# A change to a kernel

A Trainium2 kernel in Tile. Each change is traced through the code before it is run; then its result is given, and at the end why.

## The inputs

From the reference program:

~~~python
D_MODEL = 2048
BATCH = 1
SEQ = 256
DEPTH = 1
PLE_DIM = 256
D_FF = 5632
DIFF_HEADS = 8
DIFF_HEAD_DIM = 64
DIFF_V_DIM = 2 * DIFF_HEAD_DIM
DIFF_WIDTH = DIFF_HEADS * 2 * DIFF_HEAD_DIM
HGRN_HEADS = 8
HGRN_K = 128
HGRN_V = 128
HGRN_WIDTH = HGRN_HEADS * HGRN_K
HGRN_CHUNK = 64
Q_BLOCK = 128
REL_BUCKETS = 32
REL_MAX_DIST = 128
N_IN = 3 * DIFF_WIDTH + 4 * HGRN_WIDTH + 2 * D_MODEL
EPS = 1e-6
kernel_name = "hybrid_diffattn_hgrn2_macaron_block"
_drawn_inputs = setup_inputs
def setup_inputs(seed: int = 0) -> dict:
    key = jax.random.key(seed)
    ks = jax.random.split(key, 32)
    def nrm(k, shape, scale):
        return jax.random.normal(k, shape, jnp.float32) * scale
    def gain(k, shape):
        return 1.0 + 0.1 * jax.random.normal(k, shape, jnp.float32)
    L = DEPTH
    return {
        'x': nrm(ks[0], (BATCH, SEQ, D_MODEL), 1.0),
        'p': nrm(ks[1], (L, BATCH, SEQ, PLE_DIM), 1.0),
        'ffn1_norm': gain(ks[2], (L, D_MODEL)),
        'ffn1_w_gate': nrm(ks[3], (L, D_MODEL, D_FF), D_MODEL ** -0.5),
        'ffn1_w_up': nrm(ks[4], (L, D_MODEL, D_FF), D_MODEL ** -0.5),
        'ffn1_w_down': nrm(ks[5], (L, D_FF, D_MODEL), D_FF ** -0.5),
        'mix_norm': gain(ks[6], (L, D_MODEL)),
        'w_in': nrm(ks[7], (L, D_MODEL, N_IN), D_MODEL ** -0.5),
        'q_norm': gain(ks[8], (L, DIFF_HEAD_DIM)),
        'k_norm': gain(ks[9], (L, DIFF_HEAD_DIM)),
        'lambda_q1': nrm(ks[10], (L, DIFF_HEAD_DIM), 0.1),
        'lambda_k1': nrm(ks[11], (L, DIFF_HEAD_DIM), 0.1),
        'lambda_q2': nrm(ks[12], (L, DIFF_HEAD_DIM), 0.1),
        'lambda_k2': nrm(ks[13], (L, DIFF_HEAD_DIM), 0.1),
        'diff_subln': gain(ks[14], (L, DIFF_V_DIM)),
        'rel_bias': nrm(ks[15], (REL_BUCKETS, DIFF_HEADS), 0.5),
        'hgrn_lb_logits': nrm(ks[16], (L + 1, HGRN_WIDTH), 0.5),
        'hgrn_norm': gain(ks[17], (L, HGRN_V)),
        'w_branch_a': nrm(ks[18], (L, DIFF_WIDTH, D_MODEL), DIFF_WIDTH ** -0.5),
        'w_branch_b': nrm(ks[19], (L, HGRN_WIDTH, D_MODEL), HGRN_WIDTH ** -0.5),
        'w_out': nrm(ks[20], (L, D_MODEL, D_MODEL), D_MODEL ** -0.5),
        'ffn2_norm': gain(ks[21], (L, D_MODEL)),
        'ffn2_w_gate': nrm(ks[22], (L, D_MODEL, D_FF), D_MODEL ** -0.5),
        'ffn2_w_up': nrm(ks[23], (L, D_MODEL, D_FF), D_MODEL ** -0.5),
        'ffn2_w_down': nrm(ks[24], (L, D_FF, D_MODEL), D_FF ** -0.5),
        'ple_gate_norm': gain(ks[25], (L, D_MODEL)),
        'w_ple_gate': nrm(ks[26], (L, D_MODEL, D_MODEL), D_MODEL ** -0.5),
        'w_ple_proj': nrm(ks[27], (L, PLE_DIM, D_MODEL), PLE_DIM ** -0.5),
        'ple_post_norm': gain(ks[28], (L, D_MODEL)),
    }
def setup_inputs(seed=0):
    import zlib
    import numpy as np
    out = dict(_drawn_inputs(seed))
    spreads = {}
    factors = {'lambda_q1': 200.0,
     'hgrn_lb_logits': 3.654,
     'ple_gate_norm': 3.434,
     'lambda_q2': 60.696,
     'lambda_k2': 26.336}
    for name, (base, spread) in spreads.items():
        noise = np.random.default_rng([zlib.crc32(name.encode()), seed]).standard_normal(out[name].shape)
        drawn = base * np.exp(spread * noise) if base else spread * noise
        out[name] = __import__('jax').numpy.asarray(drawn.astype(out[name].dtype))
    for name, factor in factors.items():
        out[name] = (out[name] * factor).astype(out[name].dtype)
    return out
~~~

## The kernel

This version passes the check below.

~~~python
import math
from contextlib import ExitStack
import numpy as np
import concourse.bass as bass
import concourse.tile as tile
from concourse import mybir
from concourse._compat import with_exitstack
F32 = mybir.dt.float32
F32R = mybir.dt.float32r
BF16 = mybir.dt.bfloat16
I32 = mybir.dt.int32
AF = mybir.ActivationFunctionType
ALU = mybir.AluOpType
AX = mybir.AxisListType
PSUM = bass.MemoryType.PSUM
DRAM = bass.MemoryType.DRAM
P = 128
SEQ = 256
NT = SEQ // P
D = 2048
KD = D // P
DFF = 5632
NH = 8
HD = 64
VD = 128
PLE = 256
NB = 512
HALF = NB // 2
EPS = 1e-6
BUCKETS = 32
MAX_DIST = 128
NEG = -1e30
LAMBDA_INIT = 0.8 - 0.6 * math.exp(-0.3 * 0)
TOEP = 384
LEVELS = [1, 2, 4, 8, 16, 32, 64]
G_FFN1, G_MIX, G_FFN2, G_PLE = range(4)
S_Q, S_K, S_SUB, S_HG = range(4)
AHEAD = 3
WARM = 12
@with_exitstack
def block_kernel(ctx: ExitStack, tc: tile.TileContext, a: dict, out: bass.AP):
    nc = tc.nc
    ctx.enter_context(tc.manual_schedule())
    base = ctx.enter_context(tc.tile_pool(name="base", bufs=1))
    wp = ctx.enter_context(tc.tile_pool(name="wp", bufs=4))
    psA = ctx.enter_context(tc.tile_pool(name="psA", bufs=4, space=PSUM))
    psT = ctx.enter_context(tc.tile_pool(name="psT", bufs=2, space=PSUM))
    psM = ctx.enter_context(tc.tile_pool(name="psM", bufs=2, space=PSUM))
    dr = ctx.enter_context(tc.tile_pool(name="dr", bufs=1, space=DRAM))
    uid = [0]
    def T(pool, shape, tag, dt=F32, **kw):
        uid[0] += 1
        return pool.tile(shape, dt, tag=tag, name=f"{tag}_{uid[0]}", **kw)
    def tcol(tt):
        return slice(tt * P, (tt + 1) * P)
    def ccol(c):
        return slice(c * NB, (c + 1) * NB)
    plan = []
    def add(w, chunks, groups):
        plan.extend((w, c, g) for c in chunks for g in range(groups))
    KG, FG, HG = KD // 2, DFF // P // 2, NH // 2
    MIX = ["q0", "k0", "v0", "q1", "k1", "v1", "i0", "i1", "a0", "f0", "o0", "f1", "o1", "g0", "g1", "a1", "a2", "a3"]
    FIRST = {"q": 0, "k": 2, "v": 4, "o": 6, "f": 8, "i": 10, "g": 12, "a": 14, "b": 18}
    add("gu1", range(DFF // HALF), KG)
    add("down1", range(D // NB), FG)
    for m in MIX:
        add("w_in", [FIRST[m[0]] + int(m[1])], KG)
    add("w_a", range(4), HG)
    for c in range(4):
        add("w_in", [FIRST["b"] + c], KG)
        add("w_b", [c], HG)
    add("w_out", range(4), KG)
    add("gu2", range(DFF // HALF), KG)
    add("down2", range(D // NB), FG)
    add("w_pg", [0], KG)
    add("w_pp", range(4), 1)
    add("w_pg", range(1, 4), KG)
    at = [0]
    ready = {}
    before_prep = {}
    def prep(n):
        if n >= len(plan):
            return
        if n in before_prep:
            before_prep[n]()
        w, c, g = plan[n]
        raw = T(wp, [P, 2, NB], "raw")
        wh = T(wp, [P, 2, NB], "wh", F32R)
        wl = T(wp, [P, 2, NB], "wl", F32R)
        parts = [slice(0, 1), slice(1, 2)] if n == 0 else [slice(0, 2)]
        for ks in parts:
            nc.sync.dma_start(raw[:, ks, :], a[w][c, g][:, ks, :])
        for ks in parts:
            nc.scalar.copy(wh[:, ks, :], raw[:, ks, :])
            nc.vector.tensor_tensor(wl[:, ks, :], raw[:, ks, :], wh[:, ks, :].bitcast(F32), op=ALU.subtract)
        ready[n] = (wh, wl)
    tasks = []
    owed = [False]
    def spawn(task):
        alive = next(task, "end") != "end"
        if owed[0]:
            advance()
        if alive:
            tasks.append(task)
    def advance():
        owed[0] = False
        for t in list(tasks):
            if next(t, "end") == "end":
                tasks.remove(t)
    def drain():
        while tasks:
            advance()
    def product(w, c, groups, act, tail=False):
        AH, AL = act
        acc = [T(psA, [P, NB], "acc") for _ in range(NT)]
        last = 2 * groups - 1
        def mms(n, tt, g):
            wh, wl = ready[n]
            for k2 in range(2):
                kt = 2 * g + k2
                hi, lo = AH[:, kt, tcol(tt)], AL[:, kt, tcol(tt)]
                nc.tensor.matmul(acc[tt], hi, wh[:, k2, :], start=(kt == 0), stop=False)
                nc.tensor.matmul(acc[tt], hi, wl[:, k2, :], start=False, stop=False)
                nc.tensor.matmul(acc[tt], lo, wh[:, k2, :], start=False, stop=(kt == last))
        held = 3 if tail else 0
        for g in range(groups - held):
            n = at[0]
            assert plan[n] == (w, c, g), (plan[n], w, c, g)
            if owed[0]:
                advance()
            prep(n + AHEAD)
            for tt in range(NT):
                mms(n, tt, g)
            del ready[n]
            at[0] += 1
            owed[0] = True
            if g < groups - 1:
                advance()
        for tt in range(NT if held else 0):
            for i in range(held):
                mms(at[0] + i, tt, groups - held + i)
            if tt == 0:
                yield acc
        at[0] += held
        yield acc
    def run(w, c, groups, act):
        return next(product(w, c, groups, act))
    def split(H, L, src, gain=None):
        if gain is None:
            nc.scalar.copy(H, src)
            nc.vector.tensor_tensor(L, src, H.bitcast(F32), op=ALU.subtract)
        else:
            nc.scalar.activation(H, src, AF.Copy, scale=gain)
            nc.vector.scalar_tensor_tensor(L, src, gain, H.bitcast(F32), op0=ALU.mult, op1=ALU.subtract)
    def inv_rms(ss, n, count, tag):
        m = T(base, [P, n], tag + "m", bufs=2)
        nc.vector.tensor_scalar(m, ss, 1.0 / count, EPS, op0=ALU.mult, op1=ALU.add)
        r = T(base, [P, n], tag + "r", bufs=4)
        nc.gpsimd.tensor_tensor(r, m, neghalf[:, :n], op=ALU.pow)
        return r
    def row_rms(ss4):
        ss = T(base, [P, NT], "ss", bufs=2)
        nc.vector.tensor_reduce(ss, ss4, axis=AX.X, op=ALU.add)
        return inv_rms(ss, NT, D, "row")
    def square_sum(dst, src):
        junk = T(base, [P, NB], "junk", bufs=2)
        nc.scalar.activation(junk, src, AF.Square, accum_out=dst)
    def two_k_tiles(src_of, H, L, kt, gain=None):
        tp = T(psT, [P, 2, SEQ], "tp")
        for i in range(2):
            for tt in range(NT):
                nc.tensor.transpose(tp[:, i, tcol(tt)], src_of(tt, kt + i), ident)
        if gain is None:
            split(H[:, kt : kt + 2, :], L[:, kt : kt + 2, :], tp)
        else:
            for i in range(2):
                split(H[:, kt + i, :], L[:, kt + i, :], tp[:, i, :], gain[:, kt + i : kt + i + 1])
    def four_transposes(src):
        tp = T(psT, [P, 4, P], "tp")
        for i in range(4):
            nc.tensor.transpose(tp[:, i, :], src[:, i * P : (i + 1) * P], ident)
        return tp
    def new_act():
        return T(base, [P, KD, SEQ], "AH", F32R), T(base, [P, KD, SEQ], "AL", F32R)
    def new_ss4():
        return T(base, [P, NT, 4], "ss4", bufs=2)
    def residual(acc, c, scale, ss4, act, gain, done=None):
        for tt in range(NT):
            nc.vector.scalar_tensor_tensor(
                x[:, tt, ccol(c)], acc[tt], scale, x[:, tt, ccol(c)], op0=ALU.mult, op1=ALU.add
            )
            square_sum(ss4[:, tt, c : c + 1], x[:, tt, ccol(c)])
        yield
        for k in (0, 2):
            two_k_tiles(lambda tt, kt: x[:, tt, kt * P : (kt + 1) * P], act[0], act[1], 4 * c + k, gain)
            if k == 0:
                yield
        if done is not None:
            done(row_rms(ss4))
    rs = [None]
    def set_rs(r):
        rs[0] = r
    def ffn(gu, down, act, gain_next):
        with tc.tile_pool(name=gu, bufs=1) as fp:
            hH = T(fp, [P, DFF // P, SEQ], "hH", F32R)
            hL = T(fp, [P, DFF // P, SEQ], "hL", F32R)
            def hidden(acc, c):
                while rs[0] is None:
                    yield
                h = []
                for tt in range(NT):
                    s = T(fp, [P, HALF], "s", bufs=2)
                    nc.scalar.activation(s, acc[tt][:, :HALF], AF.Silu, scale=rs[0][:, tt : tt + 1])
                    h.append(T(fp, [P, HALF], "h", bufs=4))
                    nc.vector.scalar_tensor_tensor(
                        h[tt], acc[tt][:, HALF:], rs[0][:, tt : tt + 1], s, op0=ALU.mult, op1=ALU.mult
                    )
                yield
                two_k_tiles(lambda tt, kt: h[tt][:, (kt - 2 * c) * P : (kt - 2 * c + 1) * P], hH, hL, 2 * c)
            for c in range(DFF // HALF):
                acc = run(gu, c, KG, act)
                spawn(hidden(acc, c))
            nact = new_act()
            ss4 = new_ss4()
            for c in range(D // NB):
                acc = run(down, c, FG, (hH, hL))
                spawn(residual(acc, c, 0.5, ss4, nact, gain_next, set_rs if c == 3 else None))
        return nact
    gains = T(base, [P, 4, KD], "gains")
    nc.scalar.dma_start(gains, a["gains"])
    neghalf = T(base, [P, 16], "neghalf")
    nc.vector.memset(neghalf, -0.5)
    warm = T(base, [P, NB], "warm", BF16)
    nc.vector.memset(warm, 0.0)
    spin = T(psM, [P, NB], "ms")
    for _ in range(WARM):
        nc.tensor.matmul(spin, warm[:, :P], warm, start=True, stop=True)
    nc.scalar.activation(T(base, [P, 1], "one"), neghalf[:, 0:1], AF.Silu)
    small = T(base, [P, 4], "small")
    ident = T(base, [P, P], "ident")
    x = T(base, [P, NT, D], "x")
    act = new_act()
    ss4 = new_ss4()
    def load_xT(g):
        xT = T(base, [P, 2, SEQ], "junk", bufs=2)
        nc.sync.dma_start(xT, a["xT"][:, 2 * g : 2 * g + 2, :])
        for i in range(2):
            kt = 2 * g + i
            split(act[0][:, kt, :], act[1][:, kt, :], xT[:, i, :], gains[:, G_FFN1, kt : kt + 1])
    def load_x(i):
        tt, half = divmod(i, 2)
        cols = slice(half * D // 2, (half + 1) * D // 2)
        nc.sync.dma_start(x[:, tt, cols], a["x"][tcol(tt), cols])
    for g in range(KG):
        before_prep[g] = lambda g=g: load_xT(g)
    for i in range(4):
        before_prep[KG - 1 + i] = lambda i=i, f=before_prep.get(KG - 1 + i): (f and f(), load_x(i))
    for n in range(AHEAD):
        prep(n)
    nc.scalar.dma_start(ident, a["ident"])
    nc.scalar.dma_start(small, a["small"])
    def first_sums():
        for i in range(KG - 2):
            yield
        for tt in range(NT):
            for c in range(4):
                square_sum(ss4[:, tt, c : c + 1], x[:, tt, ccol(c)])
                if c % 2:
                    yield
        set_rs(row_rms(ss4))
    spawn(first_sums())
    act = ffn("gu1", "down1", act, gains[:, G_MIX])
    mid = ctx.enter_context(ExitStack())
    mp = mid.enter_context(tc.tile_pool(name="mid", bufs=1))
    GA = T(mp, [P, NT, D], "GA")
    V = T(mp, [P, NT, NH * VD], "V")
    yaH = T(mp, [P, NH, SEQ], "yaH", F32R)
    yaL = T(mp, [P, NH, SEQ], "yaL", F32R)
    gsub = T(mp, [P, 1], "gsub")
    nc.vector.tensor_scalar(gsub, small[:, S_SUB : S_SUB + 1], 1.0 - LAMBDA_INIT, None, op0=ALU.mult)
    def mix(m):
        return run("w_in", FIRST[m[0]] + int(m[1]), KG, act)
    def rcol(tt):
        return rs[0][:, tt : tt + 1]
    def spread(r, groups, width):
        return r.rearrange("p (g o) -> p g o", o=1).to_broadcast([P, groups, width])
    def copy_scaled(acc, dst, c):
        for tt in range(NT):
            nc.scalar.activation(dst[:, tt, ccol(c)], acc[tt], AF.Copy, scale=rcol(tt))
        yield
    def gate(acc, dst, c):
        for tt in range(NT):
            nc.scalar.activation(dst[:, tt, ccol(c)], acc[tt], AF.Sigmoid, scale=rcol(tt))
        yield
    def branch_input(y, H, L, gain):
        for k in range(0, NH, 2):
            tp = T(psT, [P, 2, SEQ], "tp")
            for i in range(2):
                for tt in range(NT):
                    nc.tensor.transpose(tp[:, i, tcol(tt)], y[:, tt, (k + i) * P : (k + i + 1) * P], ident)
            split(H[:, k : k + 2, :], L[:, k : k + 2, :], tp, gain)
            yield
    with tc.tile_pool(name="att", bufs=1) as ap:
        qT = T(ap, [P, NH, SEQ], "qT")
        kT = T(ap, [P, NH, SEQ], "kT")
        dv = T(ap, [P, NT, NH * VD], "dv")
        bias = T(ap, [P, NH, SEQ], "bias")
        neglam = T(ap, [P, 1], "neglam")
        def make_bias():
            relb = T(ap, [BUCKETS + 1, NH], "relb")
            hot = T(ap, [BUCKETS + 1, TOEP], "hot")
            flip = T(ap, [P, P], "flip")
            nc.gpsimd.dma_start(relb[:BUCKETS, :], a["rel_bias"])
            nc.vector.memset(relb[BUCKETS : BUCKETS + 1, :], 1.0)
            nc.gpsimd.dma_start(hot, a["onehot"])
            nc.gpsimd.dma_start(flip, a["flip"])
            lamt = T(ap, [P, 4, HD], "lamt")
            nc.gpsimd.dma_start(lamt, a["lambdas"].partition_broadcast(P))
            yield
            yield
            pv = T(psM, [P, NB], "ms")
            nc.tensor.matmul(pv[:NH, :TOEP], relb, hot, start=True, stop=True)
            vec = T(ap, [NH, TOEP], "hot")
            nc.scalar.copy(vec, pv[:NH, :TOEP])
            toep = dr.tile([NH, TOEP], F32, tag="toep", name="toep")
            nc.gpsimd.dma_start(toep, vec)
            hankel = T(ap, [P, NH, SEQ], "ya")
            nc.gpsimd.dma_start(hankel, bass.AP(toep.tensor, toep.offset, [[1, P], [TOEP, NH], [1, SEQ]]))
            lprod = T(ap, [P, 2, HD], "lprod")
            nc.vector.tensor_tensor(lprod, lamt[:, 0:2, :], lamt[:, 2:4, :], op=ALU.mult)
            lsum = T(ap, [P, 2], "lsum")
            nc.vector.tensor_reduce(lsum, lprod, axis=AX.X, op=ALU.add)
            lexp = T(ap, [P, 2], "lexp")
            nc.scalar.activation(lexp, lsum, AF.Exp)
            nc.vector.scalar_tensor_tensor(
                neglam, lexp[:, 1:2], -LAMBDA_INIT, lexp[:, 0:1], op0=ALU.add, op1=ALU.subtract
            )
            for _ in range(8):
                yield
            for h in range(0, NH, 2):
                fp = T(psM, [P, 2, SEQ], "ms")
                nc.tensor.matmul(fp, flip, hankel[:, h : h + 2, :], start=True, stop=True)
                nc.scalar.copy(bias[:, h : h + 2, :], fp)
                yield
            have.add("bias")
        have = set()
        def normed(acc, dst, c, gain, key):
            rr = []
            for tt in range(NT):
                sq = T(ap, [P, 8, HD], "sq", bufs=2)
                nc.scalar.activation(sq, acc[tt].rearrange("p (g d) -> p g d", d=HD), AF.Square, scale=rcol(tt))
                ss = T(ap, [P, 8], "qks", bufs=2)
                nc.vector.tensor_reduce(ss, sq, axis=AX.X, op=ALU.add)
                rr.append(inv_rms(ss, 8, HD, "qk"))
            yield
            yield
            t = [T(ap, [P, 8, HD], "tok", bufs=2) for _ in range(NT)]
            for tt in range(NT):
                nc.vector.scalar_tensor_tensor(
                    t[tt], acc[tt].rearrange("p (g d) -> p g d", d=HD), rcol(tt), spread(rr[tt], 8, HD),
                    op0=ALU.mult, op1=ALU.mult,
                )
            yield
            for tt in range(NT):
                tp = four_transposes(t[tt].rearrange("p g d -> p (g d)"))
                nc.scalar.activation(dst[:, 4 * c : 4 * c + 4, tcol(tt)], tp, AF.Copy, scale=gain)
                yield
            have.add(key)
        PARTS = ((0, slice(0, SEQ), slice(0, SEQ)), (1, slice(SEQ, 3 * P), slice(P, SEQ)))
        def head(h, ya):
            nmax = T(ap, [P, 2, 2], "nmax", bufs=2)
            ssum = T(ap, [P, 2, 2], "ssum", bufs=2)
            e = T(ap, [P, 2, 3 * P], "e", bufs=2)
            sps = []
            for j in range(2):
                hs = slice(j * HD, (j + 1) * HD)
                sp = T(psM, [P, NB], "ms")
                nc.tensor.matmul(sp[:, 0:SEQ], qT[hs, h, P:SEQ], kT[hs, h, :], start=True, stop=True)
                nc.tensor.matmul(sp[:, SEQ : SEQ + P], qT[hs, h, 0:P], kT[hs, h, 0:P], start=True, stop=True)
                sps.append(sp)
            yield
            for j in range(2):
                for part, cs, bs in PARTS:
                    nc.vector.scalar_tensor_tensor(
                        e[:, j, cs], sps[j][:, cs], HD ** -0.5, bias[:, h, bs], op0=ALU.mult, op1=ALU.add
                    )
                    nc.vector.tensor_reduce(
                        nmax[:, j, part : part + 1], e[:, j, cs], axis=AX.X, op=ALU.max, negate=True
                    )
                    nc.scalar.activation(
                        e[:, j, cs], e[:, j, cs], AF.Exp,
                        bias=nmax[:, j, part : part + 1], accum_out=ssum[:, j, part : part + 1],
                    )
                yield
            rr = T(ap, [P, 2, 2], "rr", bufs=2)
            nc.vector.reciprocal(rr, ssum)
            rl = T(ap, [P, 2], "rl", bufs=2)
            nc.vector.tensor_scalar(rl, rr[:, 1, :], neglam, None, op0=ALU.mult)
            for part, cs, _ in PARTS:
                nc.vector.tensor_scalar(e[:, 1, cs], e[:, 1, cs], rl[:, part : part + 1], None, op0=ALU.mult)
                nc.vector.scalar_tensor_tensor(
                    e[:, 0, cs], e[:, 0, cs], rr[:, 0, part : part + 1], e[:, 1, cs], op0=ALU.mult, op1=ALU.add
                )
            yield
            tp = T(psT, [P, 4, P], "tp")
            for i in range(3):
                nc.tensor.transpose(tp[:, i, :], e[:, 0, i * P : (i + 1) * P], ident)
            aT = T(ap, [P, 3, P], "aT", bufs=2)
            nc.scalar.copy(aT, tp[:, 0:3, :])
            yield
            while f"v{h // 4}" not in have:
                yield
            op = T(psT, [P, 4, P], "tp")
            vs = slice(h * VD, (h + 1) * VD)
            nc.tensor.matmul(op[:, 0, :], aT[:, 2, :], dv[:, 0, vs], start=True, stop=True)
            nc.tensor.matmul(op[:, 1, :], aT[:, 0, :], dv[:, 0, vs], start=True, stop=False)
            nc.tensor.matmul(op[:, 1, :], aT[:, 1, :], dv[:, 1, vs], start=False, stop=True)
            nc.scalar.copy(ya[:, :, vs], op[:, 0:2, :])
        def attention():
            ya = T(ap, [P, NT, NH * VD], "ya")
            for h in range(NH):
                while not {f"q{h // 4}", f"k{h // 4}", "bias"} <= have:
                    yield
                spawn(head(h, ya))
                for _ in range(4):
                    yield
            for _ in range(3):
                yield
            ss = T(ap, [P, NT, NH], "yas")
            for tt in range(NT):
                for g in range(2):
                    sq = T(ap, [P, 4, VD], "sq", bufs=2)
                    nc.scalar.activation(sq, ya[:, tt, ccol(g)].rearrange("p (h v) -> p h v", v=VD), AF.Square)
                    nc.vector.tensor_reduce(ss[:, tt, 4 * g : 4 * g + 4], sq, axis=AX.X, op=ALU.add)
            r = inv_rms(ss.rearrange("p t h -> p (t h)"), NT * NH, VD, "ya")
            yield
            yield
            for tt in range(NT):
                y3 = ya[:, tt, :].rearrange("p (h v) -> p h v", v=VD)
                nc.vector.tensor_tensor(y3, y3, spread(r[:, tt * NH : (tt + 1) * NH], NH, VD), op=ALU.mult)
            yield
            yield from branch_input(ya, yaH, yaL, gsub)
        spawn(make_bias())
        for m in MIX[:9]:
            acc = mix(m)
            c = int(m[1])
            if m[0] in "qk":
                which = "qk".index(m[0])
                spawn(normed(acc, (qT, kT)[which], c, small[:, S_Q + which : S_Q + which + 1], m))
            elif m[0] == "v":
                spawn(copy_scaled(acc, dv, c))
                have.add(m)
                if c == 0:
                    spawn(attention())
            elif m[0] == "i":
                spawn(copy_scaled(acc, V, c))
            else:
                spawn(gate(acc, GA, c))
        acc_f0 = mix("f0")
        drain()
    sgp = mid.enter_context(tc.tile_pool(name="sgp", bufs=1))
    SG = T(sgp, [P, NT, NH * VD], "SG")
    with tc.tile_pool(name="hg", bufs=1) as hp:
        masks = T(hp, [P, len(LEVELS), 64], "masks", I32)
        nc.gpsimd.dma_start(masks, a["masks"])
        lb2 = T(hp, [P, 2, NH], "lb2")
        nc.gpsimd.dma_start(lb2, a["lb"])
        lmax = T(hp, [P, NH], "lmax")
        lb = T(hp, [P, NH], "lbv")
        omlb = T(hp, [P, NH], "omlb")
        def lower_bound():
            yield
            nc.vector.tensor_tensor(lmax, lb2[:, 0, :], lb2[:, 1, :], op=ALU.max)
            for r in range(2):
                nc.vector.tensor_tensor(lb2[:, r, :], lb2[:, r, :], lmax, op=ALU.subtract)
            nc.scalar.activation(lb2, lb2, AF.Exp)
            nc.vector.tensor_tensor(lmax, lb2[:, 0, :], lb2[:, 1, :], op=ALU.add)
            nc.vector.reciprocal(lmax, lmax)
            nc.vector.tensor_tensor(lb, lb2[:, 0, :], lmax, op=ALU.mult)
            nc.vector.tensor_scalar(omlb, lb, -1.0, 1.0, op0=ALU.mult, op1=ALU.add)
        def silu(acc, tt, dst):
            sg = T(hp, [P, NB], "sg", bufs=2)
            nc.scalar.activation(sg, acc[tt], AF.Sigmoid, scale=rcol(tt))
            nc.vector.scalar_tensor_tensor(dst, acc[tt], rcol(tt), sg, op0=ALU.mult, op1=ALU.mult)
        def forget(acc, g, f, k):
            t = [T(hp, [P, NB], "tok", bufs=2) for _ in range(NT)]
            for tt in range(NT):
                nc.scalar.activation(t[tt], acc[tt], AF.Copy, scale=rcol(tt))
            yield
            for tt in range(NT):
                nc.scalar.activation(f[:, :, tt, :], four_transposes(t[tt]), AF.Sigmoid)
                yield
            for i in range(4):
                h = 4 * g + i
                nc.vector.tensor_scalar(
                    f[:, i], f[:, i], omlb[:, h : h + 1], lb[:, h : h + 1], op0=ALU.mult, op1=ALU.add
                )
            nc.vector.tensor_scalar(k, f, -1.0, 1.0, op0=ALU.mult, op1=ALU.add)
        def query(acc, g, q, then):
            t = [T(hp, [P, NB], "tok", bufs=2) for _ in range(NT)]
            for tt in range(NT):
                silu(acc, tt, t[tt])
            yield
            for tt in range(NT):
                nc.scalar.copy(q[:, :, tt, :], four_transposes(t[tt]))
                yield
            yield from then
        def silu_og(acc, c):
            for tt in range(NT):
                silu(acc, tt, SG[:, tt, ccol(c)])
            yield
        def halves(t, m):
            return t.rearrange("p h t (b u m) -> p (h t b) u m", u=2, m=m)
        def scores(f, k, q, A, off):
            for tt in range(NT):
                dp = T(psM, [P, 4, P], "ms")
                for i in range(4):
                    nc.tensor.matmul(dp[:, i, :], k[:, i, tt, :], q[:, i, tt, :], start=True, stop=True)
                nc.vector.tensor_tensor(
                    A[:, :, tt, :], dp, ident.rearrange("p (o n) -> p o n", o=1).to_broadcast([P, 4, P]), op=ALU.mult
                )
                yield
            S = T(hp, [P, 4, NT, P], "S")
            nc.vector.memset(S, 1.0)
            for li, m in enumerate(LEVELS):
                nb = 4 * NT * P // (2 * m)
                fv, Sv, qv = halves(f, m), halves(S, m), halves(q, m)
                qm = T(hp, [P, nb, m], "qm")
                nc.vector.tensor_tensor(qm, qv[:, :, 1, :], fv[:, :, 1, :], op=ALU.mult)
                if m == 1:
                    km = k
                else:
                    km = T(hp, [P, 4, NT, P], "km")
                    nc.vector.tensor_tensor(km, k, S, op=ALU.mult)
                yield
                up_end = fv[:, :, 1, m - 1 : m]
                lo_end = fv[:, :, 0, m - 1 : m]
                nc.vector.tensor_tensor(Sv[:, :, 0, :], Sv[:, :, 0, :], up_end.to_broadcast([P, nb, m]), op=ALU.mult)
                nc.vector.tensor_tensor(fv[:, :, 1, :], fv[:, :, 1, :], lo_end.to_broadcast([P, nb, m]), op=ALU.mult)
                yield
                lp = T(psM, [P, 4, NT, 64], "ms")
                q4 = qm.rearrange("p b m -> p (b m)").rearrange("p (h t n) -> p h t n", t=NT, n=64)
                for i in range(4):
                    for tt in range(NT):
                        nc.tensor.matmul(lp[:, i, tt, :], km[:, i, tt, :], q4[:, i, tt, :], start=True, stop=True)
                Av = A.rearrange("p h t (b u m) -> p (h t) b u m", u=2, m=m)[:, :, :, 1, :]
                lv = lp.rearrange("p h t (b m) -> p (h t) b m", m=m)
                mv = masks[:, li : li + 1, :].to_broadcast([P, 4 * NT, 64]).rearrange("p h (b m) -> p h b m", m=m)
                nc.vector.copy_predicated(Av, mv, lv)
                yield
            qm = T(hp, [P, 4, P], "qm")
            nc.vector.tensor_tensor(qm, q[:, :, 1, :], f[:, :, 1, :], op=ALU.mult)
            km = T(hp, [P, 4, P], "km")
            nc.vector.tensor_tensor(km, k[:, :, 0, :], S[:, :, 0, :], op=ALU.mult)
            yield
            lp = T(psM, [P, 4, P], "ms")
            for i in range(4):
                nc.tensor.matmul(lp[:, i, :], km[:, i, :], qm[:, i, :], start=True, stop=True)
            nc.scalar.copy(off, lp)
        def outputs(A, off, g):
            for tt in range(NT):
                op = T(psM, [P, 4, VD], "ms")
                for i in range(4):
                    vs = slice((4 * g + i) * VD, (4 * g + i + 1) * VD)
                    if tt == 0:
                        nc.tensor.matmul(op[:, i, :], A[:, i, 0, :], V[:, 0, vs], start=True, stop=True)
                    else:
                        nc.tensor.matmul(op[:, i, :], off[:, i, :], V[:, 0, vs], start=True, stop=False)
                        nc.tensor.matmul(op[:, i, :], A[:, i, 1, :], V[:, 1, vs], start=False, stop=True)
                sq = T(hp, [P, 4, VD], "sg", bufs=2)
                nc.scalar.activation(sq, op, AF.Square)
                ss = T(hp, [P, 4], "ybs", bufs=2)
                nc.vector.tensor_reduce(ss, sq, axis=AX.X, op=ALU.add)
                r = inv_rms(ss, 4, VD, "yb")
                yield
                for i in range(4):
                    vs = slice((4 * g + i) * VD, (4 * g + i + 1) * VD)
                    nc.vector.scalar_tensor_tensor(
                        SG[:, tt, vs], op[:, i, :], r[:, i : i + 1], SG[:, tt, vs], op0=ALU.mult, op1=ALU.mult
                    )
                yield
        def recurrence(g, f, k, q):
            A = T(hp, [P, 4, NT, P], "A", bufs=2)
            off = T(hp, [P, 4, P], "off", bufs=2)
            yield from scores(f, k, q, A, off)
            scored[g] = (A, off)
            busy[0] = False
        scored = {}
        busy = [False]
        def start_recurrence(g, f, k, q):
            while busy[0]:
                yield
            busy[0] = True
            yield from recurrence(g, f, k, q)
        spawn(lower_bound())
        fkq = {}
        for g in range(2):
            fkq[g] = tuple(T(hp, [P, 4, NT, P], n, bufs=2) for n in "fkq")
        spawn(forget(acc_f0, 0, fkq[0][0], fkq[0][1]))
        for m in MIX[10:]:
            acc = mix(m)
            c = int(m[1])
            if m[0] == "f":
                spawn(forget(acc, c, fkq[c][0], fkq[c][1]))
            elif m[0] == "o":
                spawn(query(acc, c, fkq[c][2], start_recurrence(c, *fkq[c])))
            elif m[0] == "g":
                spawn(silu_og(acc, c))
            else:
                spawn(gate(acc, GA, c))
        def finish():
            for g in range(2):
                while g not in scored:
                    yield
                yield from outputs(*scored[g], g)
        spawn(finish())
        def branch_a(acc, c):
            for tt in range(NT):
                nc.vector.tensor_tensor(GA[:, tt, ccol(c)], GA[:, tt, ccol(c)], acc[tt], op=ALU.mult)
            yield
        for c in range(4):
            acc = run("w_a", c, HG, (yaH, yaL))
            spawn(branch_a(acc, c))
        acc_b0 = mix("b0")
        drain()
    with tc.tile_pool(name="mrg", bufs=1) as gp:
        ybH = T(gp, [P, NH, SEQ], "ybH", F32R)
        ybL = T(gp, [P, NH, SEQ], "ybL", F32R)
        mH = T(gp, [P, KD, SEQ], "mH", F32R)
        mL = T(gp, [P, KD, SEQ], "mL", F32R)
        gb = [T(gp, [P, NB], f"gb{tt}") for tt in range(NT)]
        def gate_b(acc):
            for tt in range(NT):
                nc.scalar.activation(gb[tt], acc[tt], AF.Sigmoid, scale=rcol(tt))
            yield
        def branch_b(acc, c):
            for tt in range(NT):
                nc.vector.tensor_tensor(gb[tt], gb[tt], acc[tt], op=ALU.mult)
                nc.vector.tensor_tensor(GA[:, tt, ccol(c)], GA[:, tt, ccol(c)], gb[tt], op=ALU.add)
            yield
            for k in (0, 2):
                two_k_tiles(lambda tt, kt: GA[:, tt, kt * P : (kt + 1) * P], mH, mL, 4 * c + k)
                if k == 0:
                    yield
        for _ in branch_input(SG, ybH, ybL, small[:, S_HG : S_HG + 1]):
            pass
        for c in range(4):
            acc = acc_b0 if c == 0 else mix(f"b{c}")
            spawn(gate_b(acc))
            acc = run("w_b", c, HG, (ybH, ybL))
            spawn(branch_b(acc, c))
        act = new_act()
        ss4 = new_ss4()
        for c in range(4):
            acc = run("w_out", c, KG, (mH, mL))
            spawn(residual(acc, c, 1.0, ss4, act, gains[:, G_FFN2], set_rs if c == 3 else None))
    mid.close()
    act = ffn("gu2", "down2", act, gains[:, G_PLE])
    with tc.tile_pool(name="ple", bufs=1) as pp:
        pT = T(pp, [P, 2, SEQ], "pT")
        nc.gpsimd.dma_start(pT, a["pT"])
        gpost = T(pp, [P, D], "gpost")
        nc.gpsimd.dma_start(gpost, a["ple_post"].partition_broadcast(P))
        pact = (T(pp, [P, 2, SEQ], "pH", F32R), T(pp, [P, 2, SEQ], "pL", F32R))
        pg = T(pp, [P, NT, D], "pg")
        pss = new_ss4()
        pr = [None]
        def split_p():
            yield
            split(*pact, pT)
        def embed(acc, c):
            for tt in range(NT):
                square_sum(pss[:, tt, c : c + 1], acc[tt])
                nc.vector.tensor_tensor(pg[:, tt, ccol(c)], acc[tt], gpost[:, ccol(c)], op=ALU.mult)
            if c == 3:
                pr[0] = row_rms(pss)
                yield
                yield
                for tt in range(NT):
                    nc.vector.tensor_scalar(pg[:, tt, :], pg[:, tt, :], pr[0][:, tt : tt + 1], None, op0=ALU.mult)
            yield
        def finish_chunk(acc, c, tts=range(NT), width=NB):
            o = {}
            for tt in tts:
                o[tt] = T(pp, [P, NB], "o", bufs=4)
                for w0 in range(0, NB, width):
                    ws = slice(w0, w0 + width)
                    nc.scalar.activation(o[tt][:, ws], acc[tt][:, ws], AF.Sigmoid, scale=rcol(tt))
            if c == 0:
                for _ in range(8):
                    yield
            for tt in tts:
                for w0 in range(0, NB, width):
                    ws = slice(w0, w0 + width)
                    xs = slice(c * NB + w0, c * NB + w0 + width)
                    nc.vector.tensor_tensor(o[tt][:, ws], o[tt][:, ws], pg[:, tt, xs], op=ALU.mult)
                    nc.vector.tensor_tensor(o[tt][:, ws], o[tt][:, ws], x[:, tt, xs], op=ALU.add)
                    nc.sync.dma_start(out[tcol(tt), xs], o[tt][:, ws])
        spawn(split_p())
        spawn(finish_chunk(run("w_pg", 0, KG, act), 0))
        for c in range(4):
            spawn(embed(run("w_pp", c, 1, pact), c))
        for c in (1, 2):
            spawn(finish_chunk(run("w_pg", c, KG, act), c))
        for tt, acc in enumerate(product("w_pg", 3, KG, act, tail=True)):
            spawn(finish_chunk(acc, 3, [tt], HALF))
        drain()
def _blocks(w):
    k, n = w.shape
    return np.ascontiguousarray(w.reshape(k // (2 * P), 2, P, n // NB, NB).transpose(3, 0, 2, 1, 4))
def _gate_up(gate, up):
    k, n = gate.shape
    both = np.stack([gate.reshape(k, n // HALF, HALF), up.reshape(k, n // HALF, HALF)], axis=2)
    return _blocks(both.reshape(k, 2 * n))
def _feature_major(w):
    n, m = w.shape
    return np.ascontiguousarray(w.reshape(n // P, P, m).transpose(1, 0, 2))
def _buckets(dist):
    n = np.maximum(dist, 0)
    exact = BUCKETS // 2
    nf = np.maximum(n, 1).astype(np.float32)
    large = exact + (
        np.log(nf / np.float32(exact)) / np.float32(math.log(MAX_DIST / exact)) * np.float32(BUCKETS - exact)
    ).astype(np.int32)
    return np.where(n < exact, n, np.minimum(large, BUCKETS - 1))
def _constants():
    j = np.arange(TOEP)
    dist = SEQ - 1 - j
    hot = np.zeros((BUCKETS + 1, TOEP), np.float32)
    ok = dist >= 0
    hot[_buckets(dist)[ok], j[ok]] = 1.0
    hot[BUCKETS, ~ok] = NEG
    s = np.arange(P)[:, None]
    t = np.arange(64)[None, :]
    masks = np.stack([(s // (2 * m) == t // m) & (s % (2 * m) < m) for m in LEVELS], axis=1).astype(np.int32)
    return hot, masks
def _layout(v):
    v = {k: np.asarray(w) for k, w in v.items()}
    hot, masks = _constants()
    f = lambda w: np.ascontiguousarray(w)
    x = v["x"][0]
    gains = np.stack([v[n][0].reshape(KD, P).T for n in ("ffn1_norm", "mix_norm", "ffn2_norm", "ple_gate_norm")], axis=1)
    small = np.stack(
        [np.tile(v["q_norm"][0], 2), np.tile(v["k_norm"][0], 2), v["diff_subln"][0], v["hgrn_norm"][0]], axis=1
    )
    return {
        "xT": _feature_major(f(x.T)),
        "x": f(x),
        "pT": _feature_major(f(v["p"][0, 0].T)),
        "gains": f(gains),
        "small": f(small),
        "ident": np.eye(P, dtype=np.float32),
        "flip": f(np.eye(P, dtype=np.float32)[::-1]),
        "rel_bias": f(v["rel_bias"]),
        "onehot": hot,
        "masks": masks,
        "lambdas": f(np.stack([v[n][0] for n in ("lambda_q1", "lambda_q2", "lambda_k1", "lambda_k2")])),
        "lb": f(v["hgrn_lb_logits"].reshape(2, NH, P).transpose(2, 0, 1)),
        "ple_post": f(v["ple_post_norm"][0]),
        "gu1": _gate_up(v["ffn1_w_gate"][0], v["ffn1_w_up"][0]),
        "down1": _blocks(v["ffn1_w_down"][0]),
        "w_in": _blocks(v["w_in"][0]),
        "w_a": _blocks(v["w_branch_a"][0]),
        "w_b": _blocks(v["w_branch_b"][0]),
        "w_out": _blocks(v["w_out"][0]),
        "gu2": _gate_up(v["ffn2_w_gate"][0], v["ffn2_w_up"][0]),
        "down2": _blocks(v["ffn2_w_down"][0]),
        "w_pg": _blocks(v["w_ple_gate"][0]),
        "w_pp": _blocks(v["w_ple_proj"][0]),
    }
def build(arrays):
    import concourse.bacc as bacc
    nc = bacc.Bacc("TRN2", target_bir_lowering=False, num_devices=1)
    aps = {
        n: nc.dram_tensor(f"in_{n}", w.shape, mybir.dt.from_np(w.dtype), kind="ExternalInput").ap()
        for n, w in arrays.items()
    }
    out = nc.dram_tensor("out_y", (SEQ, D), F32, kind="ExternalOutput").ap()
    with tile.TileContext(nc) as tc:
        block_kernel(tc, aps, out)
    return nc
def kernel(**inputs):
    from concourse.bass_utils import run_bass_kernel_spmd
    arrays = _layout(inputs)
    nc = build(arrays)
    r = run_bass_kernel_spmd(nc, [{f"in_{n}": w for n, w in arrays.items()}], core_ids=[0])
    return r.results[0]["out_y"].reshape(1, SEQ, D)
~~~

## The check

Each version is built for the chip and then run in the instruction-level simulator with its race detector on. The run must end, and the outputs must be finite and agree with the reference within bounds. A version can fail by a data race, a semaphore race, a deadlock, NaN or inf, wrong values, a read of memory that it has not written, or a refusal by the build. The simulator fills memory that was never written with NaN and refuses most reads of bytes that still belong to an earlier tile. Tile gives a tile its slot at its first write; tiles of one tag take their slots in the order in which the code first writes them, while other ready work may be reordered; a deadlock over slots is found when the kernel is built.

## Change 1, to the kernel above

~~~diff
--- before.py
+++ after.py
@@ -72,9 +72,10 @@
     add("w_out", range(4), KG)
     add("gu2", range(DFF // HALF), KG)
     add("down2", range(D // NB), FG)
-    add("w_pg", [0], KG)
-    add("w_pp", range(4), 1)
-    add("w_pg", range(1, 4), KG)
+    for c in (0, 1):
+        add("w_pg", [c], KG)
+        add("w_pp", [2 * c, 2 * c + 1], 1)
+    add("w_pg", [2, 3], KG)
     at = [0]
     ready = {}
     before_prep = {}
@@ -205,6 +206,11 @@
             hH = T(fp, [P, DFF // P, SEQ], "hH", F32R)
             hL = T(fp, [P, DFF // P, SEQ], "hL", F32R)
             def hidden(acc, c):
+                if rs[0] is None:
+                    early = T(fp, [P, NT, NB], "early")
+                    for tt in range(NT):
+                        nc.scalar.copy(early[:, tt, :], acc[tt])
+                    acc = [early[:, tt, :] for tt in range(NT)]
                 while rs[0] is None:
                     yield
                 h = []
@@ -247,26 +253,22 @@
         for i in range(2):
             kt = 2 * g + i
             split(act[0][:, kt, :], act[1][:, kt, :], xT[:, i, :], gains[:, G_FFN1, kt : kt + 1])
-    def load_x(i):
-        tt, half = divmod(i, 2)
-        cols = slice(half * D // 2, (half + 1) * D // 2)
-        nc.sync.dma_start(x[:, tt, cols], a["x"][tcol(tt), cols])
+    def load_x(tt, c):
+        nc.sync.dma_start(x[:, tt, ccol(c)], a["x"][tcol(tt), ccol(c)])
     for g in range(KG):
         before_prep[g] = lambda g=g: load_xT(g)
-    for i in range(4):
-        before_prep[KG - 1 + i] = lambda i=i, f=before_prep.get(KG - 1 + i): (f and f(), load_x(i))
+        before_prep[KG + g] = lambda g=g: load_x(*divmod(g, 4))
     for n in range(AHEAD):
         prep(n)
     nc.scalar.dma_start(ident, a["ident"])
     nc.scalar.dma_start(small, a["small"])
     def first_sums():
-        for i in range(KG - 2):
+        for _ in range(KG):
             yield
         for tt in range(NT):
             for c in range(4):
                 square_sum(ss4[:, tt, c : c + 1], x[:, tt, ccol(c)])
-                if c % 2:
-                    yield
+                yield
         set_rs(row_rms(ss4))
     spawn(first_sums())
     act = ffn("gu1", "down1", act, gains[:, G_MIX])
@@ -361,6 +363,7 @@
                     op0=ALU.mult, op1=ALU.mult,
                 )
             yield
+            yield
             for tt in range(NT):
                 tp = four_transposes(t[tt].rearrange("p g d -> p (g d)"))
                 nc.scalar.activation(dst[:, 4 * c : 4 * c + 4, tcol(tt)], tp, AF.Copy, scale=gain)
@@ -401,6 +404,7 @@
                 nc.vector.scalar_tensor_tensor(
                     e[:, 0, cs], e[:, 0, cs], rr[:, 0, part : part + 1], e[:, 1, cs], op0=ALU.mult, op1=ALU.add
                 )
+            yield
             yield
             tp = T(psT, [P, 4, P], "tp")
             for i in range(3):
@@ -424,7 +428,7 @@
                 spawn(head(h, ya))
                 for _ in range(4):
                     yield
-            for _ in range(3):
+            for _ in range(4):
                 yield
             ss = T(ap, [P, NT, NH], "yas")
             for tt in range(NT):
@@ -438,6 +442,7 @@
             for tt in range(NT):
                 y3 = ya[:, tt, :].rearrange("p (h v) -> p h v", v=VD)
                 nc.vector.tensor_tensor(y3, y3, spread(r[:, tt * NH : (tt + 1) * NH], NH, VD), op=ALU.mult)
+            yield
             yield
             yield from branch_input(ya, yaH, yaL, gsub)
         spawn(make_bias())
@@ -673,11 +678,12 @@
                 square_sum(pss[:, tt, c : c + 1], acc[tt])
                 nc.vector.tensor_tensor(pg[:, tt, ccol(c)], acc[tt], gpost[:, ccol(c)], op=ALU.mult)
             if c == 3:
-                pr[0] = row_rms(pss)
+                r = row_rms(pss)
                 yield
                 yield
                 for tt in range(NT):
-                    nc.vector.tensor_scalar(pg[:, tt, :], pg[:, tt, :], pr[0][:, tt : tt + 1], None, op0=ALU.mult)
+                    nc.vector.tensor_scalar(pg[:, tt, :], pg[:, tt, :], r[:, tt : tt + 1], None, op0=ALU.mult)
+                pr[0] = r
             yield
         def finish_chunk(acc, c, tts=range(NT), width=NB):
             o = {}
@@ -686,9 +692,8 @@
                 for w0 in range(0, NB, width):
                     ws = slice(w0, w0 + width)
                     nc.scalar.activation(o[tt][:, ws], acc[tt][:, ws], AF.Sigmoid, scale=rcol(tt))
-            if c == 0:
-                for _ in range(8):
-                    yield
+            while pr[0] is None:
+                yield
             for tt in tts:
                 for w0 in range(0, NB, width):
                     ws = slice(w0, w0 + width)
@@ -697,11 +702,11 @@
                     nc.vector.tensor_tensor(o[tt][:, ws], o[tt][:, ws], x[:, tt, xs], op=ALU.add)
                     nc.sync.dma_start(out[tcol(tt), xs], o[tt][:, ws])
         spawn(split_p())
-        spawn(finish_chunk(run("w_pg", 0, KG, act), 0))
-        for c in range(4):
-            spawn(embed(run("w_pp", c, 1, pact), c))
-        for c in (1, 2):
+        for c in (0, 1):
             spawn(finish_chunk(run("w_pg", c, KG, act), c))
+            for c2 in (2 * c, 2 * c + 1):
+                spawn(embed(run("w_pp", c2, 1, pact), c2))
+        spawn(finish_chunk(run("w_pg", 2, KG, act), 2))
         for tt, acc in enumerate(product("w_pg", 3, KG, act, tail=True)):
             spawn(finish_chunk(acc, 3, [tt], HALF))
         drain()
~~~

### Trace

1. Hunks in order.
 - `plan`: `w_pg`/`w_pp` blocks are reordered.
 - `hidden`: new tile `early` [P, 2, 512] F32, 4096 B per partition, tag "early" in `fp`, which has `bufs=1`; ACT copies PSUM into it.
 - `load_x`: eight [128, 512] pieces at `before_prep[8..15]`.
 - `first_sums`: 8 yields, then one per piece.
 - `normed`, `head`, `attention`: an added yield each, and a further one before `branch_input`.
 - `embed`/`finish_chunk`: `pr[0]` is set after the scaling, and the wait is on it.
 - The final loop issues w_pg 0, w_pp 0, 1, w_pg 1, w_pp 2, 3, w_pg 2, 3.

2. Plan order. The new plan is w_pg 0 (8 groups), w_pp 0, w_pp 1, w_pg 1, w_pp 2, w_pp 3, w_pg 2, w_pg 3. The loop runs `run("w_pg", c, ...)` and then `c2 in (2c, 2c+1)` for c = 0, 1, then chunk 2, then the tail product 3. The assert in `product` matches at every n; the tail skips it for three groups but consumes the same entries.

3. Advance count in ffn1. `spawn(first_sums())` starts with `owed` False, so that call only reaches yield 1. In a product of 8 groups, `if g < groups - 1: advance()` gives 7 advances. The eighth comes inside `spawn`, after `next(task, "end")` has run the new task's first segment. Each chunk therefore gives 8 advances, the eighth placed after the first segment of `hidden`.

4. `first_sums` by hand. It has 8 + 8 = 16 yields. The spawn takes yield 1, advance 1 takes yield 2, and advance 7 takes yield 8. Advance 8 squares piece (0,0), advance 15 squares piece (1,3), and advance 16 calls `set_rs(row_rms(ss4))`.

5. Are the x pieces loaded before they are squared? Piece g is loaded at `prep(8+g)`, called at `at = 5+g`. Advance 8+g comes after group 7+g. Piece 0 loads at group 5 and is read after group 7; piece 7 loads at group 12 and is read after group 14. Every write precedes its read in the code, and Tile makes the DMA-to-ACT wait.

6. How many `early` tiles exist? Chunk 0: `hidden(acc, 0)` starts before advance 8 with `rs[0]` None, so early#1 is written by two `nc.scalar.copy`. It then yields at `while rs[0] is None`. Advance 8 runs, and chunk 1 gives advances 9..15. `spawn(hidden(acc, 1))` then calls `next(task)` before advance 16. `rs[0]` is still None, so early#2 is made and its two copies are written. Only afterwards does advance 16 run `first_sums` to `set_rs`, and then `hidden` 0, which emits the Silu reading early#1. Chunk 2 finds `rs[0]` set, so there are exactly two tiles.

7. Can both tiles live? The tile call is `T(fp, [P, NT, NB], "early")` with no `bufs=`, and the pool has `bufs=1`, so one slot. early#2 takes the slot at its first write, which needs early#1 released. early#1 is released after its accessors: the two `nc.scalar.activation(s, acc[tt][:, :HALF], AF.Silu, ...)` on ACT and two `scalar_tensor_tensor` on DVE. The code issues all of these after the early#2 copies.

8. Does a line let the readers go first? The copies into early#2 and the Silus are both on ACT, and the Trainium skill states that ScalarE's queue is strict FIFO. In code order the copy waits for a release that needs a Silu behind it in the same queue. That is a cycle. The kernel opens with `ctx.enter_context(tc.manual_schedule())`, whose body is not printed; by its name it keeps the order written. If ready work could be moved past the blocked copy, the Silus depend only on early#1 and `rs`, both obtainable, and the cycle would open. The hand placement of work elsewhere (`busy`, waits on `have`) fits a kept order.

9. SBUF for `early`. The `fp` pool holds hH and hL 2*45056, s 2048, h 4096, early 4096: 100352 B. `wp` holds 12*4096 = 49152. `base` holds AH/AL 32768, x 16384, junk 4096, warm 1024, ident 512, gains 256 and about 1.5 KB of small tags, near 56600. The sum is near 206100 B against about 212,800, so there is room, by almost 7 KB.

10. `normed` and `head` yields. `normed` writes "tok" at step 2 and reads it at steps 4 and 5; the next `normed` comes 8 advances later, within two slots. Heads start 4 advances apart; `e` (2 slots) is written from step 1 and last read at step 5, while head h+2 first writes at step 9. Head 7 spawned at advance A copies `ya` at A+6, given v1 in `have`, and `attention` squares `ya` at A+8. The added fourth yield preserves that gap.

11. The PLE tail. `finish_chunk` 0 and 1 take the four "o" slots and wait on `pr[0]`. `embed` 3 is spawned before `run("w_pg", 2, ...)` and sets `pr[0]` within two or three advances. The waiting chunks then finish during w_pg 2, so chunk 2's "o" writes come after their reads. `pr[0] = r` follows the scaling of `pg`, so consumers read scaled values. Each `acc` is read at spawn, freeing "acc" slots.

12. Weighing. The plan, loads, attention and tail close. The fault is step 6: two live `early` tiles over one slot, the second written on ACT ahead of the first's ACT readers. A slot is not handed over before its release, so neither stale bytes nor wrong values follow. The forecast is a deadlock over slots, found at the build. The remaining doubt is whether the scheduler may move the Silus ahead of the blocked copy.

Verdict before the run: it deadlocks (chance of passing: 17 in 100).

### Result

The version deadlocked.

~~~text
DeadlockException: Deadlock detected!
Tile early_92_496 (needed by I-497, InstTensorCopy from kernel.py::212) is waiting for a slot of tag 'early' of pool 'gu1' (bufs=1); all of that tag's slots are held by early_57_326.
Tile raw_120_609 (needed by I-612, InstDMACopy from kernel.py::93) is waiting for a slot of tag 'raw' of pool 'wp' (bufs=4); all of that tag's slots are held by raw_102_515, raw_110_548, raw_114_573, raw_117_591.
If the tiles on a line above must be live at the same time, raise bufs= for their tag or give some of them another tag.
  line 790, in kernel: nc = build(arrays)
  line 784, in build: with tile.TileContext(nc) as tc:
~~~

## Trying a fix

Steps 6 to 8 found it: early_92_496 (InstTensorCopy I-497) is chunk 1's tile and early_57_326 is chunk 0's, still unread, in one slot of pool 'gu1'. The raw_120_609 line is likely the same stall further on. The repair owes both tiles a slot.

~~~diff
--- before.py
+++ after.py
@@ -208,5 +208,5 @@
             def hidden(acc, c):
                 if rs[0] is None:
-                    early = T(fp, [P, NT, NB], "early")
+                    early = T(fp, [P, NT, NB], "early", bufs=2)
                     for tt in range(NT):
                         nc.scalar.copy(early[:, tt, :], acc[tt])
~~~

Only chunks 0 and 1 start with rs[0] None, so two slots hold every early tile and the copy no longer waits for a later Silu. The ffn phase grows by 4096 B per partition to about 209900 of about 212,800; the hg phase already needs about 211900. Slots of s, h and acc turn over in code order. The remaining risk is a fault in the attention or tail hunks that the deadlock hid. Chance of passing: 90 in 100.

The patched version passed the check.

The run confirms that a second slot removes the deadlock and that the larger `fp` pool builds; the patched version was not run on a chip. The patch cures the fault and keeps both early copies, at 4096 B more per partition. No run tested the other hunks alone. Another place to mend is `first_sums`: without the yield after piece (1,3), `set_rs` would run in advance 15, before chunk 1's `hidden` starts. That version was not run.

## Why change 1 failed

Tiles of one tag are first written in code order, and a slot is handed on only after the last use of the tile that holds it. When all of the tag's slots are held, a write that waits for that slot and is placed ahead of those uses on the same in-order queue therefore never becomes ready. The order of first writes is the one that the check states; that the copy was not passed by the Silus behind it is shown by the message, and the likely reason is `tc.manual_schedule()`, whose body is not printed. The first kernel had no `early`: its `first_sums` yields 6 + 4 = 10 times, so only chunk 0 waited, holding its PSUM accumulators.

On a chip. The build stops while the instructions are being ordered, so no program exists and nothing reaches a chip.

The trace in hindsight. The forecast before the run was right. Steps 6 and 7 decided it, and the recount agrees with them: 16 yields, 8 advances per chunk, and 100352 B for `fp`. Step 8 rested on a guess about `tc.manual_schedule()`, read "by its name". The result settles its open doubt, since the Silus did not pass the blocked copy. The trace did not foresee the second line of the message, the `raw` backlog. It named no second fault, and the patched version showed none. Its room of almost 7 KB in step 9 was enough for the second slot.

To carry over. When a change gives a task a buffer to hold while it waits for a value, count how many such tasks start before the value is set, including the one whose first segment runs before the advance that sets it, and compare that with the tag's slots.
